# A change to a kernel

A Trainium2 kernel in raw Bass. Each change is traced through the code before it is run; then its result is given, and at the end why.

## The inputs

From the reference program:

~~~python
D_MODEL = 1024
BATCH = 1
SEQ = 256
DEPTH = 2
N_A_LAYERS = DEPTH // 2
N_B_LAYERS = DEPTH - N_A_LAYERS
N_DENSE = (DEPTH + 1) // 2
N_MOE = DEPTH // 2
DN_HEADS = 8
DN_DK = 128
DN_DV = 128
DN_CONV = 4
DN_CHUNK = 64
SW_Q_HEADS = 16
SW_KV_HEADS = 4
SW_HEAD_DIM = 64
SW_WINDOW = 128
SW_BLOCK = 128
D_FF = 2816
N_EXPERTS = 8
TOP_K = 2
D_EXPERT = 2816
DEEP_ALPHA = (2 * DEPTH) ** 0.25
DEEP_BETA = (8 * DEPTH) ** -0.25
LN_EPS = 1e-5
RMS_EPS = 1e-6
kernel_name = "yoco_deltanet_swa_sink_alibi_moe_deepnorm"
_drawn_inputs = setup_inputs
def setup_inputs(seed: int = 0) -> dict:
    key = jax.random.key(seed)
    ks = jax.random.split(key, 20)
    f32 = jnp.float32
    D = D_MODEL
    def nrm(k, shape, scale):
        return jax.random.normal(k, shape, f32) * scale
    dn_in_width = 2 * DN_HEADS * DN_DK + 2 * DN_HEADS * DN_DV + 2 * DN_HEADS
    dt = jnp.exp(jax.random.uniform(ks[3], (N_A_LAYERS, DN_HEADS), f32,
                                    math_log(1e-3), math_log(1e-1)))
    dt_bias = dt + jnp.log(-jnp.expm1(-dt))
    n_kv = SW_KV_HEADS * SW_HEAD_DIM
    w_k = nrm(ks[7], (D, n_kv), D ** -0.5)
    w_v = nrm(ks[8], (D, n_kv), D ** -0.5 * DEEP_BETA)
    return {
        "x": jax.random.normal(ks[0], (BATCH, SEQ, D), f32),
        "dn_w_in": nrm(ks[1], (N_A_LAYERS, D, dn_in_width), D ** -0.5),
        "dn_conv_w": nrm(ks[2], (N_A_LAYERS, DN_CONV, 2 * DN_HEADS * DN_DK + DN_HEADS * DN_DV), DN_CONV ** -0.5),
        "dn_a_log": jnp.log(jax.random.uniform(ks[4], (N_A_LAYERS, DN_HEADS), f32, 1.0, 16.0)),
        "dn_dt_bias": dt_bias,
        "dn_norm_w": 1.0 + nrm(ks[5], (N_A_LAYERS, DN_DV), 0.02),
        "dn_w_out": nrm(ks[6], (N_A_LAYERS, DN_HEADS * DN_DV, D), (DN_HEADS * DN_DV) ** -0.5 * DEEP_BETA),
        "w_kv_shared": jnp.concatenate([w_k, w_v], axis=1),
        "sw_w_q": nrm(ks[9], (N_B_LAYERS, D, SW_Q_HEADS * SW_HEAD_DIM), D ** -0.5),
        "sw_sinks": nrm(ks[10], (N_B_LAYERS, SW_Q_HEADS), 1.0),
        "sw_w_out": nrm(ks[11], (N_B_LAYERS, SW_Q_HEADS * SW_HEAD_DIM, D), (SW_Q_HEADS * SW_HEAD_DIM) ** -0.5 * DEEP_BETA),
        "ffn_w_gu": nrm(ks[12], (N_DENSE, D, 2 * D_FF), D ** -0.5),
        "ffn_w_down": nrm(ks[13], (N_DENSE, D_FF, D), D_FF ** -0.5 * DEEP_BETA),
        "moe_w_router": nrm(ks[14], (N_MOE, D, N_EXPERTS), D ** -0.5),
        "moe_w_gu": nrm(ks[15], (N_MOE, N_EXPERTS, D, 2 * D_EXPERT), D ** -0.5),
        "moe_w_down": nrm(ks[16], (N_MOE, N_EXPERTS, D_EXPERT, D), D_EXPERT ** -0.5 * DEEP_BETA),
        "ln_g": 1.0 + nrm(ks[17], (DEPTH, 2, D), 0.02),
        "ln_b": nrm(ks[18], (DEPTH, 2, D), 0.02),
    }
def setup_inputs(seed=0):
    import zlib
    import numpy as np
    out = dict(_drawn_inputs(seed))
    spreads = {}
    factors = {'dn_norm_w': 8.0, 'sw_sinks': 4.658}
    for name, (base, spread) in spreads.items():
        noise = np.random.default_rng([zlib.crc32(name.encode()), seed]).standard_normal(out[name].shape)
        drawn = base * np.exp(spread * noise) if base else spread * noise
        out[name] = __import__('jax').numpy.asarray(drawn.astype(out[name].dtype))
    for name, factor in factors.items():
        out[name] = (out[name] * factor).astype(out[name].dtype)
    return out
~~~

## The kernel

This version passes the check below. Parts that the changes do not touch are left out, as marked.

~~~python
from contextlib import ExitStack
import concourse.bass as bass
from concourse import mybir
ALU = mybir.AluOpType
ACT = mybir.ActivationFunctionType
AX = mybir.AxisListType
F32 = mybir.dt.float32
F32R = mybir.dt.float32r
U32 = mybir.dt.uint32
I32 = mybir.dt.int32
P = 128
BIG = 1.0e30
# ... lines 13 to 16 left out
def trunk(nc, x_in, w_in, conv_w, a_log, dt_bias, norm_w, w_out, w_kv, w_q, sinks, w_o, w_gu, w_down,
          w_router, moe_gu, moe_down, ln_g, ln_b, out):
    _, T, D = x_in.shape
    NB = T // P
    KD = D // P
# ... lines 22 to 29 left out
    FF = w_down.shape[1]
    FC = FF // 256
    E = w_router.shape[2]
# ... lines 33 to 41 left out
    U_O = U_Q + 4
    U_MOE = U_O + 4
    CHUNKS = FF // 512 + 1
    GU_E = 4 * (CHUNKS - 1) + 2
    PER_E = GU_E + FC
# ... lines 47 to 52 left out
    with ctx:
        def sb(name, shape, dt=F32, where=None):
            return (where or ctx).enter_context(nc.sbuf_tensor(name, shape, dt))
        def sem(name):
            return ctx.enter_context(nc.semaphore(name))
# ... lines 58 to 63 left out
        ident = sb("ident", [P, P])
# ... lines 65 to 68 left out
        lnsum = sb("lnsum", [P, NB])
# ... lines 70 to 73 left out
        ps = ctx.enter_context(nc.psum_tensor("ps", [P, 8, 512], F32))
# ... lines 75 to 108 left out
        xT_hi = sb("xT_hi", [P, KD, T], F32R)
        xT_lo = sb("xT_lo", [P, KD, T], F32R)
# ... lines 111 to 130 left out
        xg = sb("xg", [P, D])
        xg_hi = sb("xg_hi", [P, KD, P], F32R)
        xg_lo = sb("xg_lo", [P, KD, P], F32R)
        sgE = sb("sgE", [P, 2, 512])
        actE = sb("actE", [P, 2, 512])
        hE_hi = sb("hE_hi", [P, 2 * FC, P], F32R)
# ... lines 137 to 149 stand in the diff
        tied = sb("tied", [P, NB * E, E])
        lgs = sb("lgs", [P, NB, E])
        rank = sb("rank", [P, NB, E])
        pick = sb("pick", [P, 2, NB, E])
        top = sb("top", [P, 2, NB, E])
        m12 = sb("m12", [P, 2, NB, 1])
# ... lines 156 to 162 stand in the diff
        hi_ready, lo_ready, unit_used = sem("hi_ready"), sem("lo_ready"), sem("unit_used")
        x_here, small_here, bcast_here = sem("x_here"), sem("small_here"), sem("bcast_here")
        ln_here, sink_here = sem("ln_here"), sem("sink_here")
        consts = sem("consts")
        turned, turn_hi, turn_lo = sem("turned"), sem("turn_hi"), sem("turn_lo")
        ln_mean, ln_square, ln_var, ln_rstd, ln_done = sem("ln_mean"), sem("ln_square"), sem("ln_var"), sem("ln_rstd"), [sem(f"ln_done{b}") for b in range(NB)]
        conv_step, tap_ready, silu_done = sem("conv_step"), sem("tap_ready"), sem("silu_done")
        z_done, cw_turned, cw_here = sem("z_done"), sem("cw_turned"), sem("cw_here")
        ab_cut, ab_mm, ab_here = sem("ab_cut"), sem("ab_mm"), sem("ab_here")
        g_act, g_dve, g_pe = sem("g_act"), sem("g_dve"), sem("g_pe")
        block0_done, x_scaled = sem("block0_done"), sem("x_scaled")
        q_turned, q_squared, k_squared, ss_here, rk_here = (
            sem(n) for n in ("q_turned", "q_squared", "k_squared", "ss_here", "rk_here"))
        kv_turned, kv_taken = sem("kv_turned"), sem("kv_taken")
        gdiff, gmin, decay_here, dmul = sem("gdiff"), sem("gmin"), sem("decay_here"), sem("dmul")
        kback, kback_taken = sem("kback"), sem("kback_taken")
        kk_mm, kk_taken, kq_taken, kq_decayed = (sem(n) for n in ("kk_mm", "kk_taken", "kq_taken", "kq_decayed"))
        kscaled, qg_here = sem("kscaled"), sem("qg_here")
        inv_id, inv_p, inv_pc, inv_r, inv_rc = (sem(f"inv_{n}") for n in ("id", "p", "pc", "r", "rc"))
        scan_mm, scan_ev = sem("scan_mm"), sem("scan_ev")
        o_mm, o_sq, o_ms, o_rms, o_done = (sem(f"o_{n}") for n in ("mm", "sq", "ms", "rms", "done"))
        zn_done = sem("zn_done")
        ffn_silu, ffn_act, ffn_hi, ffn_lo = sem("ffn_silu"), sem("ffn_act"), sem("ffn_hi"), sem("ffn_lo")
        kB_act, kB_dve, vB_here, qB_here = sem("kB_act"), sem("kB_dve"), sem("vB_here"), sem("qB_here")
        sc_mm, sc_max, sc_exp, sc_prob = sem("sc_mm"), sem("sc_max"), sem("sc_exp"), sem("sc_prob")
        pt_mm, pt_taken, pv_mm, pv_hi, pv_lo = (sem(f"{n}") for n in ("pt_mm", "pt_taken", "pv_mm", "pv_hi", "pv_lo"))
        sc_bias = sem("sc_bias")
        wab_here, wr_here = sem("wab_here"), sem("wr_here")
        xT_act, xT_dve, lg_mm, sel_here, w2_here = (sem(n) for n in ("xT_act", "xT_dve", "lg_mm", "sel_here", "w2_here"))
        w2_arg, pos_mm, route_here = (sem(n) for n in ("w2_arg", "pos_mm", "route_here"))
        oneh_here, row_here, xe_clear, dispatched = (sem(n) for n in ("oneh_here", "row_here", "xe_clear", "dispatched"))
# ... lines 194 to 199 stand in the diff
        dve_chain, act_chain, pool_chain = sem("dve_chain"), sem("act_chain"), sem("pool_chain")
        def columns(w, n0, n1, width):
            return w[:, n0:n1].rearrange("(k p) (c n) -> c p k n", p=P, n=width)
        qkv_v = columns(w_in[0], 0, QKV * P, 256)
        z_v = w_in[0][:, QKV * P:QKV * P + D].rearrange("(a k p) (c n) -> a c p k n", p=P, k=4, n=512)
        out_v = w_out[0].rearrange("(u k p) n -> u p k n", p=P, k=2)
        gu_v = columns(w_gu[0], 0, 2 * FF, 256)
        down_v = w_down[0].rearrange("(u k p) n -> u p k n", p=P, k=2)
        kv_v = columns(w_kv, 0, 2 * HKV * HD, 256)
        q_v = columns(w_q[0], 0, D, 256)
# ... lines 210 to 218 stand in the diff
            return buf[:, j % (RAW if buf is raw else CUT), :]
        def xT_part(buf, s):
            return buf[:, 4 * (s % 2):4 * (s % 2) + 4, (s // 2) * P:(s // 2) * P + P]
        @block.sync
        def _(sp_):
# ... lines 224 to 265 left out
            def experts(p):
                base = U_MOE + p * E * PER_E
# ... lines 268 to 285 left out
        def _(pool):
            n = [0]
            def link(ins):
                n[0] += 1
                ins.then_inc(pool_chain, 1)
            def settle():
                pool.wait_ge(pool_chain, n[0])
            def select(t, op, fill, base, pattern, mult):
                settle()
                link(pool.affine_select(out=t, in_=t, compare_op=op, fill=fill, base=base,
                                        pattern=pattern, channel_multiplier=mult))
# ... lines 297 to 299 left out
            pool.sem_inc(consts, 1)
# ... lines 301 to 327 left out
            pool.sem_inc(consts, 1)
# ... lines 329 to 344 left out
            for c, s in ((0, egl), (1, eg)):
                pool.tensor_tensor(kt[:, c, :, :], kt[:, c, :, :],
                                   s[:, :].unsqueeze(2).to_broadcast([P, H, P]), ALU.mult).then_inc(kscaled, 1)
# ... lines 348 to 356 left out
            for b in range(NB):
                v = zn[:, b, :].rearrange("p (h d) -> p h d", h=H)
                pool.tensor_tensor(v, v, nw[:, :].unsqueeze(1).to_broadcast([P, H, P]), ALU.mult).then_inc(zn_done, 1)
# ... lines 360 to 371 left out
            link(pool.memset(before[:, :, :], 1.0))
            select(before[:, :, :], ALU.is_gt, 0.0, 0, [[1, E], [-1, E]], 0)
            link(pool.iota(iota[:, :], [[1, P]], base=1, channel_multiplier=0, allow_small_or_imprecise_dtypes=True))
            link(pool.memset(xTf[:, 0:4, :], 0.0))
            settle()
# ... lines 377 to 383 stand in the diff
            norm(1)
            link(pool.memset(kT2[64:128, :, 0, :], 0.0))
            link(pool.memset(kT2[0:64, :, 1, :], 0.0))
            settle()
            pool.dma_start(sk[:, :], sinks[0].partition_broadcast(P)).then_inc(sink_here, 16)
            for c, (base, op) in enumerate(((0, ALU.is_ge), (P, ALU.is_gt), (0, ALU.is_ge))):
                d = dist[:, c * P:(c + 1) * P]
                link(pool.iota(d, [[-1, P]], base=base, channel_multiplier=1, allow_small_or_imprecise_dtypes=True))
                if c == 1:
                    select(d, ALU.is_gt, BIG, 0, [[1, P]], -1)
# ... lines 394 to 396 left out
            pool.sem_inc(consts, 1)
# ... lines 398 to 400 left out
            for b in range(NB):
                for i in range(2):
                    pool.indirect_dma_start(xe, bass.IndirectOffsetOnAxis(ap=row[:, i, b, :], axis=0), x[:, b, :], None
                                            ).then_inc(dispatched, 16)
            pool.wait_ge(dispatched, 32 * NB)
            def gathers(p):
                for e in range(E):
                    s = E * p + e
                    if s:
# ... lines 410 to 432 stand in the diff
        def scan_moves():
            vn = vb[:, 0, :, :], vb[:, 1, :, :]
            Wt = Dm[:, 0:H, :]
# ... lines 436 to 439 left out
        def _(act):
            def cut_hi(j, it=0):
                act.wait_ge(raw_in[j % RAW], 32 * (j // RAW + 1) + 32 * (PER_IT // RAW) * it)
                if j >= CUT:
                    act.wait_ge(unit_used, j - CUT + 1 + PER_IT * it)
                act.activation(slot(hi, j), slot(raw, j), ACT.Copy).then_inc(hi_ready, 1)
            def used(j, it=0):
                act.wait_ge(unit_used, j + 1 + PER_IT * it)
            def copy(dst, src, scale=1.0):
                return act.activation(dst, src, ACT.Copy, scale=scale)
            def turn(i):
                for s in range(4):
                    act.wait_ge(turned, 4 * i + s + 1)
                    copy(xT_part(xT_hi, s), ps[:, 4 + s, :].rearrange("p (k t) -> p k t", k=4)).then_inc(turn_hi, 1)
            def deviation(i, b, bank):
                act.wait_ge(ln_mean, 2 * i + b + 1)
                act.activation(ps[:, bank + 2 * b:bank + 2 * b + 2, :].rearrange("p b n -> p (b n)"), x[:, b, :], ACT.Square,
                               scale=1.0 / 32, bias=lnmu32[:, b:b + 1], accum_out=lnvr[:, b:b + 1]).then_inc(ln_square, 1)
                act.wait_ge(ln_square, 2 * i + b + 1)
                act.activation(lnve[:, b:b + 1], lnvr[:, b:b + 1], ACT.Copy, bias=1e-5).then_inc(ln_var, 1)
            act.dma_start(wab[:, :, :], w_in[0][:, QKV * P + D:].rearrange("(k p) n -> p k n", p=P)).then_inc(wab_here, 16)
            act.dma_start(cw_rows[:, :], conv_w[0].rearrange("a (c p) -> (a c) p", p=P)).then_inc(small_here, 16)
            act.wait_ge(wab_here, 16)
            copy(wab_hi[:, :, :], wab[:, :, :]).then_inc(ab_cut, 1)
# ... lines 464 to 466 left out
            copy(cw[:, :], ps[:, 0, 0:TAPS * QKV]).then_inc(cw_here, 1)
# ... lines 468 to 479 left out
            def squares(which, ready_, done, junk):
                for gr in range(4):
                    b, h0 = gr // 2, 4 * (gr % 2)
                    act.wait_ge(ready_, gr + 1)
                    for i in range(4):
                        last = act.activation(junk(gr, i), ps[:, 4 + gr, i * P:(i + 1) * P], ACT.Square,
                                              accum_out=ss[:, which, h0 + i, b:b + 1])
# ... lines 487 to 531 left out
            def take_kq(gr):
                act.wait_ge(kk_mm, gr + 1)
                copy(DT[:, 4 * gr:4 * gr + 4, :], ps[:, 2 * (gr % 2) + 1, :].rearrange("p (h c) -> p h c", h=4)).then_inc(kq_taken, 1)
            def identity(gr):
                act.wait_ge(kq_decayed, gr + 1)
                copy(Tm[:, 4 * gr:4 * gr + 4, :], ident[:, :].unsqueeze(1).to_broadcast([P, 4, P])).then_inc(inv_id, 1)
# ... lines 538 to 543 left out
            for q in range(4, 4 * 7):
                s = slice(4 * (q % 4), 4 * (q % 4) + 4)
                act.wait_ge(inv_p, q - 3)
                copy(Pm[:, s, :], ps[:, 4 + q % 2, :].rearrange("p (h c) -> p h c", h=4)).then_inc(inv_pc, 1)
# ... lines 548 to 552 left out
            def o_squares(gr):
                act.wait_ge(o_mm, gr + 1)
                for i in range(4):
                    n_ = 4 * gr + i
                    last = act.activation(Pm[:, n_, :], ps[:, O_BANK[gr], i * P:(i + 1) * P], ACT.Square,
                                          accum_out=ms[:, n_:n_ + 1])
# ... lines 559 to 574 left out
            def ffn_round(c):
                act.wait_ge(ffn_act, c + 1)
                copy(hT_hi[:, 2 * c:2 * c + 2, :], hf[:, c % 2, :].rearrange("p (m t) -> p m t", m=2)).then_inc(ffn_hi, 1)
# ... lines 578 to 594 left out
            for m in range(2):
                copy(kT2[0:64, 2 * m, 0, :], ps[0:64, m, 0:T]).then_inc(kB_act, 1)
                copy(kT2[64:128, 2 * m, 1, :], ps[0:64, m, 0:T]).then_inc(kB_act, 1)
            cut_hi(U_KV + 1 + AHEAD)
            def queries(u):
                used(U_Q + u)
                for m in range(2):
                    copy(qT[:, 2 * u + m, :], ps[:, Q_BANK[u % 2], m * T:(m + 1) * T],
                         scale=float(HD) ** -0.5).then_inc(qB_here, 1)
            def exps(gi):
                st = gi % 2
                act.wait_ge(sc_max, gi + 1)
                for b in range(NB):
                    for i in range(GQ):
                        s = sS[:, st, i, 0:P] if b == 0 else sS[:, st, i, P:3 * P]
                        act.activation(s, s, ACT.Exp, bias=nmax[:, st, b, i:i + 1],
                                       accum_out=ssum[:, st, b, i:i + 1])
                act.activation(ske[:, st, :, :], ske[:, st, :, :], ACT.Exp).then_inc(sc_exp, 1)
            def turn_probs(gi):
                for r in range(3):
                    n_ = 3 * gi + r
                    act.wait_ge(pt_mm, n_ + 1)
                    copy(pT[:, 4 * r:4 * r + 4, :], ps[:, 4 + n_ % 2, :].rearrange("p (h q) -> p h q", h=4)).then_inc(pt_taken, 1)
            def attended(gi):
                act.wait_ge(pv_mm, gi + 1)
                copy(oT_hi[:, 2 * gi:2 * gi + 2, :], ps[:, 6, :].rearrange("p (k t) -> p k t", k=2)).then_inc(pv_hi, 1)
# ... lines 621 to 645 left out
            def xT_copy(i):
                act.wait_ge(turned, 16 + i + 1)
                copy(xT_part(xTf, i), ps[:, 4 + i, :].rearrange("p (k t) -> p k t", k=4)).then_inc(xT_act, 1)
# ... lines 649 to 651 left out
            def experts(p):
                base = U_MOE + p * E * PER_E
                def round_xg(s):
                    for i in range(2):
                        act.wait_ge(xg_turned, 2 * s + i + 1)
                        copy(xg_hi[:, 4 * i:4 * i + 4, :], ps[:, 6 + i, :].rearrange("p (k s) -> p k s", k=4)).then_inc(xg_hi_here, 1)
                def round_h(s, c):
                    act.wait_ge(ff_turned, CHUNKS * s + c + 1)
                    n_ = 4 if c < CHUNKS - 1 else 2
                    copy(hE_hi[:, 4 * c:4 * c + n_, :], ps[:, 6 + c % 2, 0:n_ * P].rearrange("p (m s) -> p m s", m=n_)).then_inc(h_hi, 1)
                def turn_of(it, last):
                    for b in range(2):
                        s = E * p + b + 2 * it
                        for l in range(PER_E):
                            j = base + PER_E * b + l
                            if not (last and PER_E * b + l + AHEAD >= PER_IT):
                                cut_hi(j + AHEAD, it)
# ... lines 669 to 674 stand in the diff
                                    used(j, it)
                                    act.activation(sgE[:, c % 2, 0:256], ps[:, 2 * (c % 2), 0:256], ACT.Silu).then_inc(silu_here, 1)
                                elif c < CHUNKS - 1 and t == 0 and a == 1:
                                    used(j, it)
                                    act.activation(sgE[:, c % 2, :], ps[:, 2 * (c % 2), :], ACT.Silu).then_inc(silu_here, 1)
                                elif c >= 1 and t == 1 and a == 0:
                                    round_h(s, c - 1)
                            elif l == GU_E:
                                round_h(s, CHUNKS - 2)
                            elif l == GU_E + 2:
                                round_h(s, CHUNKS - 1)
# ... lines 686 to 696 stand in the diff
                        cut_hi(base + l)
                round_xg(E * p)
                if p == 0:
                    act.wait_ge(w2_arg, 1)
                    act.activation(gw[:, :, 1:2], gw[:, :, 0:1], ACT.Exp).then_inc(w2_here, 1)
# ... lines 702 to 705 left out
                    for it in range(TURNS - 1):
                        turn_of(it, False)
                turn_of(TURNS - 1, True)
# ... lines 709 to 714 stand in the diff
                deviation(3, b, 4)
        @block.vector
        def _(dve):
            n = [0]
            def link(ins):
                n[0] += 1
                ins.then_inc(dve_chain, 1)
            def settle():
                dve.wait_ge(dve_chain, n[0])
            def step(ins):
                link(ins)
                settle()
            def cut_lo(j, it=0):
                dve.wait_ge(hi_ready, j + 1 + PER_IT * it)
                dve.tensor_tensor(slot(lo, j), slot(raw, j), slot(hi, j).bitcast(F32), ALU.subtract).then_inc(lo_ready, 1)
            def used(j, it=0):
                dve.wait_ge(unit_used, j + 1 + PER_IT * it)
            def turn(i):
                for s in range(4):
                    dve.wait_ge(turn_hi, 4 * i + s + 1)
                    dve.tensor_tensor(xT_part(xT_lo, s), ps[:, 4 + s, :].rearrange("p (k t) -> p k t", k=4),
                                      xT_part(xT_hi, s).bitcast(F32), ALU.subtract).then_inc(turn_lo, 1)
            def norm(i, bank, last=None):
                def pair(bank, b):
                    return ps[:, bank + 2 * b:bank + 2 * b + 2, :].rearrange("p b n -> p (b n)")
                def mean(b):
                    if bank is not None:
                        if b == 0:
                            dve.wait_ge(block0_done, i + 1)
                        else:
# ... lines 745 to 756 stand in the diff
                    if b == 0:
                        dve.wait_ge(ln_here, 32 * (i + 1))
                    link(dve.scalar_tensor_tensor(out=pair(bank or 0, b), in0=x[:, b, :], scalar=lnmu[:, b:b + 1], in1=lng[:, :],
                                                  op0=ALU.subtract, op1=ALU.mult))
                def finish(b):
                    settle()
# ... lines 763 to 777 stand in the diff
            dve.sem_inc(conv_step, 12)
            dve.sem_inc(act_here, 2)
            dve.sem_inc(h_here, 2)
            dve.wait_ge(ab_cut, 1)
            dve.tensor_tensor(wab_lo[:, :, :], wab[:, :, :], wab_hi[:, :, :].bitcast(F32), ALU.subtract).then_inc(ab_cut, 1)
# ... lines 783 to 787 left out
            def project(u):
                for d in range(1, TAPS):
                    for m in range(2):
# ... lines 791 to 796 left out
                        dve.scalar_tensor_tensor(out=conv[:, t, d:T], in0=ps[:, t % 4, 0:T - d], scalar=cw[:, w:w + 1],
                                                 in1=conv[:, t, d:T], op0=ALU.mult, op1=ALU.add).then_inc(conv_step, 1)
# ... lines 799 to 812 left out
            dve.tensor_scalar(sp[4][:, :, :], sp[3][:, :, :], 1.0, None, ALU.add).then_inc(g_dve, 1)
# ... lines 814 to 833 left out
            dve.tensor_tensor(sp[0][:, 0, :], ps[:, 6, 2 * H:3 * H], G[:, 0, :], ALU.subtract).then_inc(g_dve, 1)
            project(6)
            for gr in range(4):
                s = slice(4 * gr, 4 * gr + 4)
                dve.wait_ge(g_pe, 2 + gr)
                dve.tensor_tensor(Nm[:, s, :], ps[:, 4 + gr, :].rearrange("p (h c) -> p h c", h=4),
                                  over(G[:, gr // 2, 4 * (gr % 2):4 * (gr % 2) + 4]), ALU.subtract).then_inc(gdiff, 1)
# ... lines 841 to 854 left out
            dve.tensor_scalar(ss[:, 1, :, :], ss[:, 1, :, :], 1e-6, None, ALU.add).then_inc(ss_here, 1)
# ... lines 856 to 900 left out
            def mean_square(gr):
# ... lines 902 to 904 left out
                dve.scalar_tensor_tensor(out=ms[:, s], in0=ms[:, s], scalar=1.0 / DK, in1=ss[:, 0, hs, b],
                                         op0=ALU.mult, op1=ALU.add).then_inc(o_ms, 1)
            def gated(gr):
                dve.wait_ge(o_rms, gr + 1)
                for i in range(4):
                    n_ = 4 * gr + i
# ... lines 911 to 928 left out
            def ffn_rest(c):
                dve.wait_ge(ffn_hi, c + 1)
                s = slice(2 * c, 2 * c + 2)
                dve.tensor_tensor(hT_lo[:, s, :], hf[:, c % 2, :].rearrange("p (m t) -> p m t", m=2),
                                  hT_hi[:, s, :].bitcast(F32), ALU.subtract).then_inc(ffn_lo, 1)
# ... lines 934 to 960 left out
            def scores(gi):
# ... lines 962 to 979 left out
                dve.tensor_tensor(ske[:, st, :, :], skb, smax[:, st, :, :], ALU.subtract).then_inc(sc_max, 1)
# ... lines 981 to 988 left out
            def attended(gi):
                dve.wait_ge(pv_hi, gi + 1)
                s = slice(2 * gi, 2 * gi + 2)
                dve.tensor_tensor(oT_lo[:, s, :], ps[:, 6, :].rearrange("p (k t) -> p k t", k=2),
                                  oT_hi[:, s, :].bitcast(F32), ALU.subtract).then_inc(pv_lo, 1)
# ... lines 994 to 1013 left out
            dve.tensor_copy(xT_part(xTf, 3), ps[:, 7, :].rearrange("p (k t) -> p k t", k=4)).then_inc(xT_dve, 1)
            each = [P, NB, E]
# ... lines 1016 to 1026 left out
            step(dve.tensor_tensor(by_block(beaten[:, :, E:2 * E]), by_block(tied[:, :, :]),
                                   before[:, :, :].unsqueeze(1).to_broadcast([P, NB, E, E]), ALU.mult))
            step(dve.tensor_reduce(rank[:, :, :], by_block(beaten[:, :, :]), AX.X, ALU.add))
# ... lines 1030 to 1032 left out
            step(dve.tensor_tensor(place[:, :, :], ps[:, 5, 0:NB * E].rearrange("p (b e) -> p b e", b=NB), sel[:, :, :], ALU.mult))
            for b in range(NB):
                last = dve.tensor_scalar(oneh[:, b, :], iota[:, :], place[:, b, 0:1], None, ALU.is_equal)
            last.then_inc(oneh_here, 1)
            cut_lo(U_O + 2 + AHEAD)
# ... lines 1038 to 1064 stand in the diff
                    for i in range(2):
                        dve.wait_ge(xg_hi_here, 2 * s + i + 1)
                        dve.tensor_tensor(xg_lo[:, 4 * i:4 * i + 4, :], ps[:, 6 + i, :].rearrange("p (k s) -> p k s", k=4),
                                          xg_hi[:, 4 * i:4 * i + 4, :].bitcast(F32), ALU.subtract).then_inc(xg_here, 1)
                def rest_h(s, c):
                    dve.wait_ge(h_hi, CHUNKS * s + c + 1)
                    n_ = 4 if c < CHUNKS - 1 else 2
                    dve.tensor_tensor(hE_lo[:, 4 * c:4 * c + n_, :], ps[:, 6 + c % 2, 0:n_ * P].rearrange("p (m s) -> p m s", m=n_),
                                      hE_hi[:, 4 * c:4 * c + n_, :].bitcast(F32), ALU.subtract).then_inc(h_here, 1)
                def turn_of(it, last):
                    for b in range(2):
                        s = E * p + b + 2 * it
                        for l in range(PER_E):
                            j = base + PER_E * b + l
                            if l < GU_E:
                                c, t, a = chunk_unit(l)
                                if c == CHUNKS - 1 and a == 1:
                                    used(j, it)
# ... lines 1083 to 1085 left out
                                elif c < CHUNKS - 1 and t == 1 and a == 1:
                                    used(j, it)
                                    dve.wait_ge(silu_here, CHUNKS * s + c + 1)
                                    dve.tensor_tensor(actE[:, c % 2, :], sgE[:, c % 2, :], ps[:, 2 * (c % 2) + 1, :],
# ... lines 1090 to 1095 stand in the diff
                            elif l == GU_E:
                                rest_h(s, CHUNKS - 2)
                            elif l == GU_E + 2:
                                rest_h(s, CHUNKS - 1)
                            elif l == GU_E + 5:
                                if not (last and b == 1):
                                    rest_xg(s + 1)
                if p:
                    for l in range(AHEAD):
                        cut_lo(base + l)
# ... lines 1106 to 1109 left out
                    with dve.Fori(0, TURNS - 1) as it:
                        turn_of(it, False)
                else:
# ... lines 1113 to 1123 stand in the diff
            def mm(dst, lhsT, rhs, start, stop):
                return pe.matmul(dst, lhsT, rhs, start=start, stop=stop)
            def ready(j, it=0):
                pe.wait_ge(lo_ready, j + 1 + PER_IT * it)
            def turn(i, src, made=None):
                for s in range(4):
                    if made is not None:
                        made(s)
                    for q in range(4):
                        last = pe.transpose(ps[:, 4 + s, q * P:(q + 1) * P], src(s // 2, 4 * (s % 2) + q), ident[:, :])
# ... lines 1134 to 1146 left out
            def to_channels(j, banks, turned_now=None):
                ready(j)
                w_hi = slot(hi, j).rearrange("p (k n) -> p k n", k=KD)
                w_lo = slot(lo, j).rearrange("p (k n) -> p k n", k=KD)
# ... lines 1151 to 1159 left out
                last.then_inc(unit_used, 1)
            def to_tokens(units, k0, nk, first, final, dsts, a_hi, a_lo, norm_follows=False):
# ... lines 1162 to 1164 left out
                for b in range(NB):
                    t = slice(b * P, b * P + P)
                    for n_, j in enumerate(units):
                        w_hi = slot(hi, j).rearrange("p (k n) -> p k n", k=nk)
                        w_lo = slot(lo, j).rearrange("p (k n) -> p k n", k=nk)
# ... lines 1170 to 1177 left out
                        if b == NB - 1:
                            last.then_inc(unit_used, 1)
# ... lines 1180 to 1187 left out
            pe.transpose(ps[:, 0, 0:TAPS * QKV], cw_rows[:, :], ident[0:TAPS * QKV, 0:TAPS * QKV]).then_inc(cw_turned, 1)
# ... lines 1189 to 1220 left out
            mm(ps[:, 6, 2 * H:3 * H], ones[:, :], g[:, 0, :], True, True).then_inc(g_pe, 1)
# ... lines 1222 to 1269 left out
            def first(q):
# ... lines 1271 to 1273 left out
                for i in range(4):
                    n_ = 4 * (q % 4) + i
                    last = mm(ps[:, 4 + q % 2, i * P:(i + 1) * P], Dm[:, n_, :], Nm[:, n_, :], True, True)
                last.then_inc(inv_p, 1)
            def second(q):
# ... lines 1279 to 1281 left out
                for i in range(4):
                    n_ = 4 * (q % 4) + i
# ... lines 1284 to 1333 left out
            pe.wait_ge(ffn_act, FC - 2)
# ... lines 1335 to 1337 left out
            pe.wait_ge(ffn_lo, FC)
# ... lines 1339 to 1358 left out
            def attend(gi):
                pe.wait_ge(sc_prob, gi + 1)
                for r in range(3):
                    n_ = 3 * gi + r
                    if n_ >= 2:
                        pe.wait_ge(pt_taken, n_ - 1)
# ... lines 1365 to 1429 left out
            mm(ps[:, 5, E:2 * E], ones[:, :], sel[:, 0, :], False, True).then_inc(pos_mm, 1)
# ... lines 1431 to 1442 left out
            def experts(p):
                base = U_MOE + p * E * PER_E
                def turn_xg(s):
                    pe.wait_ge(gathered, 16 * s)
                    for i in range(2):
                        for q in range(4):
                            k = 4 * i + q
                            last = pe.transpose(ps[:, 6 + i, q * P:(q + 1) * P], xg[:, k * P:(k + 1) * P], ident[:, :])
                        last.then_inc(xg_turned, 1)
                def turn_h(s, c):
                    pe.wait_ge(act_here, CHUNKS * s + c + 3)
                    pe.wait_ge(h_here, CHUNKS * s + c + 1)
# ... lines 1455 to 1460 stand in the diff
                        for l in range(PER_E):
                            j = base + PER_E * b + l
                            if l < GU_E:
# ... lines 1464 to 1469 left out
                                w_hi = slot(hi, j).rearrange("p (k n) -> p k n", k=4)
                                w_lo = slot(lo, j).rearrange("p (k n) -> p k n", k=4)
                                dst = ps[:, 2 * (c % 2) + t, :]
                                for kk in range(4):
                                    k = 4 * a + kk
                                    mm(dst, xg_hi[:, k, :], w_hi[:, kk, :], k == 0, False)
                                    mm(dst, xg_hi[:, k, :], w_lo[:, kk, :], False, False)
                                    last = mm(dst, xg_lo[:, k, :], w_hi[:, kk, :], False, k == KD - 1)
# ... lines 1478 to 1491 stand in the diff
                                        for i in range(2):
                                            last = mm(ps[:, 4 + i, :], h[:, k, :], w[:, kk, i * 512:(i + 1) * 512],
                                                      k == 0 and n_ == 0, k == 2 * FC - 1 and n_ == 2)
                                last.then_inc(unit_used, 1)
                                if d == 1:
                                    turn_h(s, CHUNKS - 1)
                                if d == 4 and not (final and b == 1):
# ... lines 1499 to 1505 left out
                else:
                    for it in range(TURNS - 1):
                        turn_of(it, False)
# ... lines 1509 to 1515 stand in the diff
def kernel(**inputs):
    import numpy as np
# ... lines 1518 to 1528 left out
~~~

## The check

Each version is built for the chip and then run in the instruction-level simulator with its race detector on. The run must end, and the outputs must be finite and agree with the reference within bounds. A version can fail by a data race, a semaphore race, a deadlock, NaN or inf, wrong values, a read of memory that it has not written, or a refusal by the build. The simulator fills memory that was never written with NaN and refuses most reads of bytes that still belong to an earlier tile. The race detector takes semaphore waits and drains, with what follows from them, as order. Queue order serves between TensorE's matmuls and transposes, except in the row-tile case below; on another engine it does not order a compute instruction's write after an earlier compute instruction's read, whatever the distance. It also counts as data races, when nothing orders them, two engines on one PSUM bank and 32-partition quadrant, reads included; two matmuls from different row tiles of one tiling mode into one bank and quadrant; and two Pool instructions in which different Q7 cores both read or both write the same 16 partitions, the cores being counted from each operand's start partition. A wait on an engine's compute instruction covers its earlier compute instructions. Most reads of SBUF or PSUM bytes last written under another tensor's name are refused, padding included.

## Change 1, to the kernel above

~~~diff
--- before.py
+++ after.py
@@ -137,13 +137,22 @@
         hE_lo = sb("hE_lo", [P, 2 * FC, P], F32R)
         ysb = sb("ysb", [P, D])
         picked = sb("picked", [P, NB, 2, D])
+        y_hi = xT_hi[:, 0:4, :].rearrange("p (i k) t -> p i (k t)", i=2)
+        y_lo = xT_lo[:, 0:4, :].rearrange("p (i k) t -> p i (k t)", i=2)
+        oneh7 = sb("oneh7", [P, NB, P])
+        onehT = sb("onehT", [P, NB, P], F32R)
         xTf = sb("xTf", [P, KD, T])
         oneh = sb("oneh", [P, NB, P])
         iota = sb("iota", [P, P])
         first_row = sb("first_row", [P, E])
-        prow = sb("prow", [P, 2, NB, E])
-        psum_row = sb("psum_row", [P, 2, NB, 1])
-        row = sb("row", [P, 2, NB, 1], I32)
+        last_place = sb("last_place", [P, E])
+        stored = sb("stored", [P, 2, NB, E])
+        rowno = sb("rowno", [P, 3, NB * E])
+        prow = sb("prow", [P, 6, NB, E])
+        psum_row = sb("psum_row", [P, 6, NB, 1])
+        row = sb("row", [P, 6, NB, 1], I32)
+        gpair = sb("gpair", [P, NB, 2])
+        g7 = sb("g7", [P, NB, 1])
         wr = sb("wr", [P, KD, E])
         before = sb("before", [P, E, E])
         beaten = sb("beaten", [P, NB * E, 2 * E])
@@ -156,7 +165,6 @@
         sel = sb("sel", [P, NB, E])
         gw = sb("gw", [P, NB, 4])
         place = sb("place", [P, NB, E])
-        rowno = sb("rowno", [P, NB, E])
         cmax = sb("cmax", [P, 1])
         cint = sb("cint", [P, 1], I32)
         raw_in = [sem(f"raw_in{i}") for i in range(RAW)]
@@ -194,6 +202,8 @@
         gathered, xg_turned, xg_hi_here, xg_here = (sem(n) for n in ("gathered", "xg_turned", "xg_hi_here", "xg_here"))
         silu_here, act_here, ff_turned, h_hi, h_here = (sem(n) for n in ("silu_here", "act_here", "ff_turned", "h_hi", "h_here"))
         ys_clear = sem("ys_clear")
+        oneh7_here, onehT_mm, y_half, y_hi_here, y_lo_here, spread, spread_added, late_added = (
+            sem(n) for n in ("oneh7_here", "onehT_mm", "y_half", "y_hi_here", "y_lo_here", "spread", "spread_added", "late_added"))
         y_out, y_there, y_free = sem("y_out"), sem("y_there"), sem("y_free")
         picked_here = [sem(f"picked_here{b}") for b in range(NB)]
         out_done = sem("out_done")
@@ -210,9 +220,10 @@
         o_v = w_o[0].rearrange("(u k p) n -> u p k n", p=P, k=2)
         mgu_v = moe_gu[0].rearrange("e (a k p) n -> a e p k n", p=P, k=4)
         xe = nc.dram_tensor("xe", [E * 2 * P, D], F32).ap()
-        ys = nc.dram_tensor("ys", [E * 2 * P, D], F32).ap()
+        ys = nc.dram_tensor("ys", [E * 2 * P + P, D], F32).ap()
+        NO_ROW = E * 2 * P
         xe_v = xe.rearrange("(e q s) d -> q e s d", q=2, s=P)
-        ys_v = ys.rearrange("(e q s) d -> q e s d", q=2, s=P)
+        ys_v = ys[0:NO_ROW, :].rearrange("(e q s) d -> q e s d", q=2, s=P)
         mdown_v = moe_down[0].rearrange("e (u k p) n -> u e p k n", p=P, k=2)
         block = ctx.enter_context(nc.Block())
         def slot(buf, j):
@@ -377,7 +388,11 @@
             zeros = xTf[:, 0:4, :].rearrange("p k t -> p (k t)").unsqueeze(1)
             pool.dma_start(xe.rearrange("(r s) d -> s r d", s=P), zeros.to_broadcast([P, 2 * E, D])).then_inc(xe_clear, 16)
             pool.dma_start(ys_v[1].rearrange("e s d -> s e d"), zeros.to_broadcast([P, E, D])).then_inc(ys_clear, 16)
-            link(pool.iota(first_row[:, :], [[2 * P, E]], base=-1, channel_multiplier=0, allow_small_or_imprecise_dtypes=True))
+            pool.dma_start(ys[NO_ROW - 2 * P:NO_ROW - P, :], xTf[:, 0:4, :].rearrange("p k t -> p (k t)")).then_inc(ys_clear, 16)
+            pool.dma_start(ys[NO_ROW:NO_ROW + P, :], xTf[:, 0:4, :].rearrange("p k t -> p (k t)")).then_inc(ys_clear, 16)
+            link(pool.memset(last_place[:, :], float(P)))
+            select(last_place[:, :], ALU.is_ge, 0.0, E - 2, [[-1, E]], 0)
+            link(pool.iota(first_row[:, :], [[2 * P, E]], base=-1 - NO_ROW, channel_multiplier=0, allow_small_or_imprecise_dtypes=True))
             pool.dma_start(wr[:, :, :], w_router[0].rearrange("(k p) e -> p k e", p=P)).then_inc(wr_here, 16)
             settle()
             pool.sem_inc(consts, 1)
@@ -410,23 +425,23 @@
                         pool.wait_ge(xg_turned, 2 * s)
                         pool.dma_start(xg[:, :], xe_v[p][e]).then_inc(gathered, 16)
                     if e >= 2:
-                        pool.wait_ge(y_there, 16 * (s - 1))
+                        pool.wait_ge(y_there, 16 * (s - 1 - p))
                         pool.sem_inc(y_free, 1)
-                for s in range(E * p + E - 1, E * p + E + 1):
-                    pool.wait_ge(y_there, 16 * s)
+                for n_ in range(E * p + E - 1 - p, E * p + E):
+                    pool.wait_ge(y_there, 16 * n_)
                     pool.sem_inc(y_free, 1)
+                for b in range(NB):
+                    for i in range(2):
+                        pool.indirect_dma_start(picked[:, b, i, :], None, ys,
+                                                bass.IndirectOffsetOnAxis(ap=row[:, 2 + 2 * p + i, b, :], axis=0)
+                                                ).then_inc(picked_here[b], 16)
             pool.sem_inc(y_free, 1)
+            pool.wait_ge(ys_clear, 48)
             gathers(0)
             pool.wait_ge(route_here, 1)
             full = pool.value_load(cint[0:1, 0:1], min_val=0, max_val=T)
             with pool.If(full > P):
                 gathers(1)
-            pool.wait_ge(ys_clear, 16)
-            for b in range(NB):
-                for i in range(2):
-                    pool.indirect_dma_start(picked[:, b, i, :], None, ys,
-                                            bass.IndirectOffsetOnAxis(ap=row[:, i, b, :], axis=0)
-                                            ).then_inc(picked_here[b], 16)
             norm(3)
         Q_BANK = (3, 7)
         O_BANK = (6, 7, 2, 3)
@@ -669,6 +684,9 @@
                             if p == 0 and last and b == 0 and l == GU_E + 8:
                                 act.wait_ge(dispatched, 32 * NB)
                                 copy(x[:, :, :], x[:, :, :], scale=ALPHA).then_inc(x_scaled, 1)
+                            if p == 0 and it == 0 and b == 0 and l == 6:
+                                act.wait_ge(onehT_mm, 1)
+                                copy(onehT[:, :, :], ps[:, 5, 0:NB * P].rearrange("p (b t) -> p b t", b=NB)).then_inc(y_out, 1)
                             if l < GU_E:
                                 c, t, a = chunk_unit(l)
                                 if c == CHUNKS - 1 and a == 1:
@@ -686,11 +704,11 @@
                             elif l == GU_E + 5:
                                 if not (last and b == 1):
                                     round_xg(s + 1)
-                            elif l == PER_E - 1:
-                                act.wait_ge(y_free, s + 1)
+                            elif l == PER_E - 1 and not (p == 0 and last and b == 1):
+                                act.wait_ge(y_free, s + 1 - p)
                                 used(j, it)
                                 copy(ysb[:, :], ps[:, 4:6, :].rearrange("p b n -> p (b n)")).then_inc(y_out, 1)
-                                act.wait_ge(y_out, s + 2)
+                                act.wait_ge(y_out, s + 3)
                                 act.dma_start(ys_v[p][b + 2 * it], ysb[:, :]).then_inc(y_there, 16)
                 if p:
                     for l in range(AHEAD):
@@ -709,6 +727,12 @@
             experts(0)
             act.wait_ge(route_here, 1)
             full = act.value_load(cint[0:1, 0:1], min_val=0, max_val=T)
+            for i in range(2):
+                if i == 0:
+                    act.wait_ge(y_half, 1)
+                else:
+                    used(U_MOE + E * PER_E - 1)
+                copy(y_hi[:, i, :], ps[:, 4 + i, :]).then_inc(y_hi_here, 1)
             with act.If(full > P):
                 experts(1)
             for b in range(NB):
@@ -745,12 +769,6 @@
                             used(last)
                         step(dve.scalar_tensor_tensor(out=x[:, b, :], in0=x[:, b, :], scalar=ALPHA, in1=pair(bank, b),
                                                       op0=ALU.mult, op1=ALU.add, accum_out=lnsum[:, b:b + 1]))
-                    else:
-                        dve.wait_ge(picked_here[b], 32)
-                        step(dve.scalar_tensor_tensor(out=x[:, b, :], in0=picked[:, b, 0, :], scalar=gw[:, b, 2:3],
-                                                      in1=x[:, b, :], op0=ALU.mult, op1=ALU.add))
-                        step(dve.scalar_tensor_tensor(out=x[:, b, :], in0=picked[:, b, 1, :], scalar=gw[:, b, 3:4],
-                                                      in1=x[:, b, :], op0=ALU.mult, op1=ALU.add, accum_out=lnsum[:, b:b + 1]))
                     dve.tensor_scalar(lnmu32[:, b:b + 1], lnsum[:, b:b + 1], -1.0 / (32 * D), None, ALU.mult).then_inc(ln_mean, 1)
                     step(dve.tensor_scalar(lnmu[:, b:b + 1], lnsum[:, b:b + 1], 1.0 / D, None, ALU.mult))
                 def centre(b):
@@ -763,15 +781,18 @@
                     dve.wait_ge(ln_rstd, 2 * i + b + 1)
                     dve.scalar_tensor_tensor(out=x[:, b, :], in0=pair(bank or 0, b), scalar=lnrs[:, b:b + 1], in1=lnb[:, :],
                                              op0=ALU.mult, op1=ALU.add).then_inc(ln_done[b], 1)
-                mean(0)
-                centre(0)
                 if bank is None:
+                    mean(0)
                     mean(1)
+                    centre(0)
+                    centre(1)
                     finish(0)
                 else:
+                    mean(0)
+                    centre(0)
                     finish(0)
                     mean(1)
-                centre(1)
+                    centre(1)
                 finish(1)
             def over(v, width=P):
                 return v.unsqueeze(2).to_broadcast([P, v.shape[1], width])
@@ -1038,27 +1059,40 @@
             def route():
                 for i in range(2):
                     link(dve.tensor_scalar(pick[:, i, :, :], rank[:, :, :], float(i), None, ALU.is_equal))
-                link(dve.tensor_tensor(rowno[:, :, :], place[:, :, :], first_row[:, :].unsqueeze(1).to_broadcast(each), ALU.add))
+                where = rowno[:, 0, :].rearrange("p (b e) -> p b e", b=NB)
+                link(dve.tensor_tensor(where, place[:, :, :], first_row[:, :].unsqueeze(1).to_broadcast(each), ALU.add))
+                link(dve.tensor_tensor(stored[:, 0, :, :], place[:, :, :], last_place[:, :].unsqueeze(1).to_broadcast(each), ALU.is_le))
+                link(dve.tensor_scalar(stored[:, 1, :, :], place[:, :, :], float(P), None, ALU.is_gt))
                 settle()
+                step(dve.tensor_tensor(rowno[:, 1:3, :], stored[:, :, :, :].rearrange("p q b e -> p q (b e)"),
+                                       rowno[:, 0:1, :].to_broadcast([P, 2, NB * E]), ALU.mult))
+                link(dve.tensor_tensor(prow[:, :, :, :].rearrange("p (q i) b e -> p q i (b e)", i=2),
+                                       pick[:, :, :, :].rearrange("p i b e -> p i (b e)").unsqueeze(1).to_broadcast([P, 3, 2, NB * E]),
+                                       rowno[:, :, :].unsqueeze(2).to_broadcast([P, 3, 2, NB * E]), ALU.mult))
                 for i in range(2):
-                    link(dve.tensor_tensor(prow[:, i, :, :], pick[:, i, :, :], rowno[:, :, :], ALU.mult))
                     link(dve.tensor_tensor(top[:, i, :, :], pick[:, i, :, :], lgs[:, :, :], ALU.mult))
                 dve.wait_ge(pos_mm, 2)
                 link(dve.tensor_reduce(cmax[:, :], ps[:, 4, 2 * E:3 * E], AX.X, ALU.max))
                 settle()
                 dve.sem_inc(y_out, 1)
+                link(dve.tensor_reduce(psum_row[:, :, :, :], prow[:, :, :, :], AX.X, ALU.add))
                 for i in range(2):
-                    link(dve.tensor_reduce(psum_row[:, i, :, :], prow[:, i, :, :], AX.X, ALU.add))
                     link(dve.tensor_reduce(m12[:, i, :, :], top[:, i, :, :], AX.X, ALU.add))
                 dve.tensor_copy(cint[:, :], cmax[:, :]).then_inc(route_here, 1)
                 settle()
+                step(dve.tensor_scalar(psum_row[:, :, :, :], psum_row[:, :, :, :], float(NO_ROW), None, ALU.add))
                 dve.tensor_copy(row[:, :, :, :], psum_row[:, :, :, :]).then_inc(row_here, 1)
                 dve.tensor_tensor(gw[:, :, 0:1], m12[:, 1, :, :], m12[:, 0, :, :], ALU.subtract).then_inc(w2_arg, 1)
+                for b in range(NB):
+                    last = dve.tensor_scalar(oneh7[:, b, :], iota[:, :], place[:, b, E - 1:E], None, ALU.is_equal)
+                last.then_inc(oneh7_here, 1)
                 cut_lo(U_O + 3 + AHEAD)
                 dve.wait_ge(w2_here, 1)
                 step(dve.tensor_scalar(gw[:, :, 2:3], gw[:, :, 1:2], 1.0, None, ALU.add))
                 step(dve.reciprocal(gw[:, :, 2:3], gw[:, :, 2:3]))
                 step(dve.tensor_tensor(gw[:, :, 3:4], gw[:, :, 1:2], gw[:, :, 2:3], ALU.mult))
+                step(dve.tensor_tensor(gpair[:, :, :], pick[:, :, :, E - 1].rearrange("p i b -> p b i"), gw[:, :, 2:4], ALU.mult))
+                link(dve.tensor_reduce(g7[:, :, :], gpair[:, :, :], AX.X, ALU.add))
             def experts(p):
                 base = U_MOE + p * E * PER_E
                 def rest_xg(s):
@@ -1090,6 +1124,8 @@
                                                       ALU.mult).then_inc(act_here, 1)
                             if not (last and PER_E * b + l + AHEAD >= PER_IT):
                                 cut_lo(j + AHEAD, it)
+                            if p == 0 and last and b == 1 and l in (12, 14, 16, 18):
+                                add_picked(*divmod((l - 12) // 2, 2))
                             if l < GU_E:
                                 if 1 <= c < CHUNKS - 1 and t == 1 and a == 0:
                                     rest_h(s, c - 1)
@@ -1113,11 +1149,34 @@
                     for it in range(TURNS - 1):
                         turn_of(it, False)
                 turn_of(TURNS - 1, True)
+            def add_picked(b, i):
+                dve.wait_ge(picked_here[b], 32)
+                dve.wait_ge(x_scaled, 1)
+                step(dve.scalar_tensor_tensor(out=x[:, b, :], in0=picked[:, b, i, :], scalar=gw[:, b, 2 + i:3 + i],
+                                              in1=x[:, b, :], op0=ALU.mult, op1=ALU.add))
             experts(0)
             full = dve.value_load(cint[0:1, 0:1], min_val=0, max_val=T)
+            for i in range(2):
+                dve.wait_ge(y_hi_here, i + 1)
+                last = dve.tensor_tensor(y_lo[:, i, :], ps[:, 4 + i, :], y_hi[:, i, :].bitcast(F32), ALU.subtract)
+                last.then_inc(y_lo_here, 1)
+            dve.wait_ge(y_lo_here, 2)
+            dve.sem_inc(y_out, 1)
+            for b in range(NB):
+                dve.wait_ge(spread, b + 1)
+                dve.scalar_tensor_tensor(out=x[:, b, :], in0=ps[:, 2 * b:2 * b + 2, :].rearrange("p i n -> p (i n)"),
+                                         scalar=g7[:, b, :], in1=x[:, b, :], op0=ALU.mult, op1=ALU.add,
+                                         accum_out=lnsum[:, b:b + 1]).then_inc(spread_added, 1)
+            dve.wait_ge(spread_added, 2)
             with dve.If(full > P):
                 experts(1)
-            dve.wait_ge(x_scaled, 1)
+                for b in range(NB):
+                    dve.wait_ge(picked_here[b], 64)
+                    for i in range(2):
+                        dve.scalar_tensor_tensor(out=x[:, b, :], in0=picked[:, b, i, :], scalar=gw[:, b, 2 + i:3 + i],
+                                                 in1=x[:, b, :], op0=ALU.mult, op1=ALU.add,
+                                                 accum_out=lnsum[:, b:b + 1]).then_inc(late_added, 1)
+                        dve.wait_ge(late_added, 2 * b + i + 1)
             norm(3, None)
         @block.tensor
         def _(pe):
@@ -1455,6 +1514,13 @@
                     for m in range(4 if c < CHUNKS - 1 else 2):
                         last = pe.transpose(ps[:, 6 + c % 2, m * P:(m + 1) * P], actE[:, c % 2, m * P:(m + 1) * P], ident[:, :])
                     last.then_inc(ff_turned, 1)
+                def last_unit(w_hi, w_lo):
+                    for i in range(2):
+                        for kk in range(2):
+                            k = 2 * FC - 2 + kk
+                            for n_, (h, w) in enumerate(((hE_hi, w_hi), (hE_hi, w_lo), (hE_lo, w_hi))):
+                                last = mm(ps[:, 4 + i, :], h[:, k, :], w[:, kk, i * 512:(i + 1) * 512], False, kk == 1 and n_ == 2)
+                        last.then_inc(y_half if i == 0 else unit_used, 1)
                 def turn_of(it, final):
                     for b in range(2):
                         s = E * p + b + 2 * it
@@ -1478,14 +1544,22 @@
                                 last.then_inc(unit_used, 1)
                                 if c >= 1 and t == 0 and a == 1:
                                     turn_h(s, c - 1)
+                                if p == 0 and it == 0 and b == 0 and l == 5:
+                                    pe.wait_ge(oneh7_here, 1)
+                                    for bb in range(NB):
+                                        last = pe.transpose(ps[:, 5, bb * P:(bb + 1) * P], oneh7[:, bb, :], ident[:, :])
+                                    last.then_inc(onehT_mm, 1)
                             else:
                                 d = l - GU_E
                                 pe.wait_ge(h_here, CHUNKS * s + d // 2 + 3)
                                 if d == 0:
-                                    pe.wait_ge(y_out, s + 1)
+                                    pe.wait_ge(y_out, s + 2)
                                 ready(j, it)
                                 w_hi = slot(hi, j).rearrange("p (k n) -> p k n", k=2)
                                 w_lo = slot(lo, j).rearrange("p (k n) -> p k n", k=2)
+                                if p == 0 and final and b == 1 and l == PER_E - 1:
+                                    last_unit(w_hi, w_lo)
+                                    continue
                                 for kk in range(2):
                                     k = 2 * d + kk
                                     for n_, (h, w) in enumerate(((hE_hi, w_hi), (hE_hi, w_lo), (hE_lo, w_hi))):
@@ -1509,7 +1583,14 @@
                 turn_of(TURNS - 1, True)
             experts(0)
             full = pe.value_load(cint[0:1, 0:1], min_val=0, max_val=T)
+            for b in range(NB):
+                for i in range(2):
+                    pe.wait_ge(y_lo_here, i + 1)
+                    mm(ps[:, 2 * b + i, :], onehT[:, b, :], y_hi[:, i, :], True, False)
+                    last = mm(ps[:, 2 * b + i, :], onehT[:, b, :], y_lo[:, i, :], False, True)
+                last.then_inc(spread, 1)
             with pe.If(full > P):
+                pe.wait_ge(spread_added, 2)
                 experts(1)
 _INS = ["x", "dn_w_in", "dn_conv_w", "dn_a_log", "dn_dt_bias", "dn_norm_w", "dn_w_out", "w_kv_shared", "sw_w_q",
         "sw_sinks", "sw_w_out", "ffn_w_gu", "ffn_w_down", "moe_w_router", "moe_w_gu", "moe_w_down", "ln_g", "ln_b"]
~~~

### Trace

1. Hunks in order.
 - Buffers: views `y_hi`/`y_lo` on `xT_hi`/`xT_lo`; new `oneh7`, `onehT`, `last_place`, `stored`, `gpair`, `g7`; `rowno`, `prow`, `psum_row`, `row` grow.
 - Semaphores: eight new ones.
 - DRAM: `ys` gains 128 rows from `NO_ROW` = 2048.
 - Pool set-up: two more zero DMAs on `ys_clear`, `last_place`, a shifted `first_row`.
 - Pool `gathers`: new `y_there` counts; picks move inside; `ys_clear` wait is 48.
 - ACT: `onehT` copy from bank 5, no store for expert 7 of p=0, `y_out` offset, `y_hi` copies.
 - DVE: norm order, route arithmetic, `add_picked`, `y_lo`, spread adds, late adds.
 - PE: `last_unit`, transposes of `oneh7`, `y_out` offset, spread matmuls into banks 0-3.

2. Row numbers. `first_row` is 256e - 1 - 2048, so `rowno[:, 0]` is the true row minus 2048. `last_place` keeps 128 where `E - 2 - e >= 0` (e = 0..6) and becomes 0 for e = 7. `stored[0]` is place <= 128 for e <= 6. For e = 7 it is place <= 0, which a chosen token never meets. `stored[1]` is place > 128. After the `float(NO_ROW)` add, a masked entry is row 2048 and an unmasked one its true row. Set q takes indices 2q+i, so dispatch reads 0,1 and the gathers read `2 + 2 * p + i`: 2,3 then 4,5. Consistent. The `prow` operands are [P,3,2,16] on all three sides, and its inputs are settled by the `step` before it.

3. Does a gather touch unwritten `ys` rows? p=0 reads first halves of experts 0-6, or row 2048. The seven stores cover the former, a new zero DMA the latter. p=1 reads second halves (zeroed by `ys_v[1]`, then stored) or row 2048. `pool.wait_ge(ys_clear, 48)` precedes both. The DMA at `NO_ROW - 2 * P` clears rows 1792-1919, expert 7's first half, which no store now touches. Closed.

4. `y_there`/`y_free`. p=0 makes stores s = 0..6. Pool starts `y_free` at 1; e=2 waits 16 and gives 2; e=7 waits 96 and gives 7; the tail `range(7, 8)` waits 112 and gives 8. ACT at s=0 wants 1, s=6 wants 7. For p=1, s=8 wants `s + 1 - p` = 8, present. e=2 (s=10) waits 128, which is seven stores plus s=8, giving 9 for s=9. e=7 waits 208 and gives 14; the tail waits 224 and 240, giving 15 for s=15. No hang, and every `ysb` overwrite follows the preceding store.

5. `y_out`. Route gives 1 and the `onehT` copy 2. PE at s=0 waits 2; ACT's copy makes 3 and ACT waits `s + 3` = 3. At s=6 the value is 9, and PE at s=7 waits 9. Expert 7 adds none from ACT; DVE adds one after both `y_lo` reads, giving 10. PE at s=8 waits 10, and ACT then waits 11. Banks 4 and 5 are thus not rewritten before both readers finish.

6. Can the bank-5 detour collide or deadlock? Route's earlier bank-5 read produced `place`, and `oneh7_here` comes later. PE transposes after l=5; down-projection starts at l = `GU_E` = 22, behind `y_out` 2. ACT at l=6 waits `onehT_mm`, having already cut its unit. PE's l=5 needs earlier units, chunk 0's activation and `oneh7_here`, which DVE raises in route, so no cycle forms. The transposed one-hot has slots on partitions and tokens on the free axis, as `lhsT` requires. Both matmul operands are F32R, written by ACT and DVE.

7. `last_unit`. d = 10 gives k = 20, 21 = 2*FC-1. Bank 4 takes its six matmuls, then `y_half`; bank 5 takes its own, then `unit_used`. All use start False, continuing groups opened at k=0 in separate banks, so no written-bits are cleared. ACT reads bank 4 while PE writes bank 5, a different bank. The `continue` skips the ordinary matmuls and increment (both replaced) and the d==1 and d==4 turns. The old contents of `xT_hi`/`xT_lo` feed projections that finished many units earlier.

8. Spread matmuls write banks 0-3. The last chunks used 0,1 (c=4) and 2,3 (c=5). PE waited for the corresponding `act_here` in `turn_h`, and those DVE multiplies wait for `silu_here`, so all readers are done. DVE reads banks 0,1 after `spread` 1 while PE fills 2,3. `pe.wait_ge(spread_added, 2)` guards experts(1). The DVE add has one PSUM tensor, one SBUF tensor and an SBUF scalar: legal.

9. Does DVE waiting on picks inside expert 7 hang? `add_picked` at l=12 waits 32 on `picked_here[b]`. Pool issues the picks after 112 on `y_there`; store s=6 comes from ACT and depends only on expert 6. `x_scaled` is raised by ACT in expert 6 at l=30. The four calls give (0,0),(0,1),(1,0),(1,1). Each is a `step`, so the in-place chain on `x` is waited, as the Trainium skill's VectorE page asks: its DRAIN does not make same-engine read-after-write safe.

10. Values. `g7` sums the pick of expert 7 times the two weights. `iota` runs 1..128, so overflow tokens get a zero column and are added late from set 2. `lnsum` is last written by the spread add on the complete `x`, or by the second late add. `g7`'s unsettled `link` is covered by the `settle` in `add_picked`.

11. The late path. Stores for p=1 follow the first picks: PE waits `spread_added` 2 before experts(1), and DVE's spread adds follow `add_picked`; `y_free` 8 alone would not order them, since it precedes the picks. The rows differ: first halves and 2048 against second halves. `picked` is rewritten only after `y_there` 240, whose chain passes DVE work that follows `add_picked`. Closed.

12. Norm. For `bank is None` both means come first, then centres into banks 0-3; ACT's deviations use 4-7 behind `ln_mean` 7 and 8. DVE's reads of 4,5 ended at `y_lo_here` 2, and, unless experts(1) runs, PE's writes of 0-3 at `spread` 2. The dropped `x_scaled` wait now sits in `add_picked`.

13. Source of the new zero DMAs: `xTf[:, 0:4, :]`, later overwritten by `xT_copy`. What orders these reads before that write? In the old code the single `ys_clear` DMA needed the same order, and no printed line gives it. If an unseen line waits for `ys_clear` 16, three DMAs can now satisfy it together and leave a read open. The deciding lines are left out; the printed ones neither close this nor show a failure.

14. Forecast. Counts, banks, rows and in-place chains close. The riskiest new access is the spread write into banks 0-3, closed by the `act_here` wait in `turn_h` and by `spread_added`. The residual risk is step 13, a race if an old threshold of 16 remains. A pass is the more likely outcome.

Verdict before the run: it passes the check (chance of passing: 68 in 100).

### Result

The version passed the check. It also gave the right result on a Trainium2 chip.

## Why change 1 passed

A near version deadlocked:

~~~text
DeadlockException: Deadlock detected!
simulate(): machine quiescent with 11 timeline(s) still parked — deadlock:
  Core 0: DVE waits for an instruction of its own.
  The program has branches, so an instruction said to be still to come may never run.
  Core 0: DVE is stuck at I-6952 (TensorScalarPtr, kernel.py:772): dve_chain (Sem225) is 108 and must be >= 112. DVE I-6953 (TensorScalarPtr, kernel.py:773) would add 1, but comes 1 instruction after this wait, on the same engine; 2 more instructions would add to it.
[cut]
~~~

From that version to this one:

~~~diff
--- before.py
+++ after.py
@@ -203,6 +203,6 @@
         silu_here, act_here, ff_turned, h_hi, h_here = (sem(n) for n in ("silu_here", "act_here", "ff_turned", "h_hi", "h_here"))
         ys_clear = sem("ys_clear")
-        oneh7_here, onehT_mm, y_half, y_hi_here, y_lo_here, spread, spread_added = (
-            sem(n) for n in ("oneh7_here", "onehT_mm", "y_half", "y_hi_here", "y_lo_here", "spread", "spread_added"))
+        oneh7_here, onehT_mm, y_half, y_hi_here, y_lo_here, spread, spread_added, late_added = (
+            sem(n) for n in ("oneh7_here", "onehT_mm", "y_half", "y_hi_here", "y_lo_here", "spread", "spread_added", "late_added"))
         y_out, y_there, y_free = sem("y_out"), sem("y_there"), sem("y_free")
         picked_here = [sem(f"picked_here{b}") for b in range(NB)]
@@ -1150,9 +1150,9 @@
                         turn_of(it, False)
                 turn_of(TURNS - 1, True)
-            def add_picked(b, i, **sums):
+            def add_picked(b, i):
                 dve.wait_ge(picked_here[b], 32)
                 dve.wait_ge(x_scaled, 1)
                 step(dve.scalar_tensor_tensor(out=x[:, b, :], in0=picked[:, b, i, :], scalar=gw[:, b, 2 + i:3 + i],
-                                              in1=x[:, b, :], op0=ALU.mult, op1=ALU.add, **sums))
+                                              in1=x[:, b, :], op0=ALU.mult, op1=ALU.add))
             experts(0)
             full = dve.value_load(cint[0:1, 0:1], min_val=0, max_val=T)
@@ -1173,6 +1173,9 @@
                 for b in range(NB):
                     dve.wait_ge(picked_here[b], 64)
-                    add_picked(b, 0)
-                    add_picked(b, 1, accum_out=lnsum[:, b:b + 1])
+                    for i in range(2):
+                        dve.scalar_tensor_tensor(out=x[:, b, :], in0=picked[:, b, i, :], scalar=gw[:, b, 2 + i:3 + i],
+                                                 in1=x[:, b, :], op0=ALU.mult, op1=ALU.add,
+                                                 accum_out=lnsum[:, b:b + 1]).then_inc(late_added, 1)
+                        dve.wait_ge(late_added, 2 * b + i + 1)
             norm(3, None)
         @block.tensor
~~~

The easiest place to break was the late add under `dve.If(full > P)`. The build-time counter `n[0]` in `link` advances whether or not the branch runs, but `dve_chain` rises only if it does. The passing version keeps the chain out of the branch: each late add does `.then_inc(late_added, 1)`, and `dve.wait_ge(late_added, 2 * b + i + 1)` asks for 1 to 4 inside the same branch. Nothing outside waits on `late_added`.

The near version called `add_picked` four times there, each through `step`. With the branch skipped, `n[0]` was four ahead. The message fits exactly: `dve_chain` "is 108 and must be >= 112". Counting back, the chain stood at 107 and the counter at 111; the `step` on `lnmu` in `mean(0)` made them 108 and 112. The stuck TensorScalarPtr is likely `lnmu32` of `mean(1)`: the next one adds 1, and the two adds still to come match `centre(0)` and `centre(1)`. That the branch was skipped is inferred from the gap of four.

The rule comes from the code of `link` and `settle` together with the message: a running count that a wait after the branch uses may not cross a conditional increment that the skipped branch leaves out and nothing makes up. The four `add_picked` calls in expert 7 stand outside this branch, so they always count.

The trace in hindsight. No step decided the main risk. Steps 9 and 10 check the `add_picked` chain and the late sums, but none asks what `n[0]` does when `dve.If(full > P)` is skipped, so "in-place chains close" in step 14 was asserted without that test.

Step 9 is false in "depends only on expert 6": store s=6 also waits `y_free` 7, which Pool raises after `y_there` 96, the store of s=5. No cycle follows.

Step 8 is false in one detail: chunk c=5 does not use bank 3. `GU_E` gives it two units, a=0 and a=1, which fill one bank, and its Silu reads `ps[:, 2 * (c % 2), 0:256]`, so it uses bank 2 alone; bank 3 was last used by c=3. The same wait covers both, so the conclusion stands.

The other counts recount correctly: `y_out` 10 and 11, and `y_there` 112, 128, 208 and 240. The `act_here` wait that step 8 names without a number is for 50 at the last chunk of expert 7.

Step 13 rested on left-out lines. The result settles its doubt in the simulator: no race on `xTf`. For the chip there is only the right result of its run. The late branch itself is likely not run.

To carry over. When an add moves under a runtime `If`, check whether it raises a semaphore whose expected value is counted while the program is built, and whether any wait after the branch uses that count with the branch skipped.
